# A change to a kernel

A Trainium2 kernel in raw Bass. Each change is traced through the code before it is run; then its result is given, and at the end why.

## The inputs

From the reference program:

~~~python
D_MODEL = 1024
BATCH = 1
SEQ = 256
DEPTH = 2
N_MIXERS = 2
SSM_GROUP = 16
SSM_GROUPS = D_MODEL // SSM_GROUP
SSM_STATE = 64
ATTN_HEADS = 8
ATTN_HD = D_MODEL // ATTN_HEADS // 2
Q_BLOCK = 128
REL_BUCKETS = 32
REL_MAX_EXACT = REL_BUCKETS // 2
REL_MAX_DIST = 128
D_FF = 2816
N_EXPERTS = 8
TOP_K = 2
RMS_EPS = 1e-6
N_SSM_LAYERS = (DEPTH + 1) // 2
N_ATTN_LAYERS = DEPTH // 2
N_DENSE_LAYERS = (DEPTH + 1) // 2
N_MOE_LAYERS = DEPTH // 2
kernel_name = "hybrid_s5_diffattn_moe_trunk"
_drawn_inputs = setup_inputs
def setup_inputs(seed: int = 0) -> dict:
    key = jax.random.key(seed)
    ks = jax.random.split(key, 24)
    nrm = jax.random.normal
    D, G, P, C, F, E = D_MODEL, SSM_GROUPS, SSM_STATE, SSM_GROUP, D_FF, N_EXPERTS
    NA, NB, ND, NM = N_SSM_LAYERS, N_ATTN_LAYERS, N_DENSE_LAYERS, N_MOE_LAYERS
    a_im0 = jnp.pi * jnp.arange(P, dtype=jnp.float32)
    return {
        "x": nrm(ks[0], (BATCH, SEQ, D), jnp.float32),
        "norm_mix_g": 1.0 + 0.01 * nrm(ks[1], (DEPTH, D)),
        "norm_ffn_g": 1.0 + 0.01 * nrm(ks[2], (DEPTH, D)),
        "final_norm_g": 1.0 + 0.01 * nrm(ks[3], (D,)),
        "ssm_a_re": -0.5 + 0.01 * nrm(ks[4], (NA, G, P)),
        "ssm_a_im": a_im0 + 0.01 * nrm(ks[5], (NA, G, P)),
        "ssm_log_dt": jax.random.uniform(ks[6], (NA, G), minval=math.log(1e-3), maxval=math.log(1e-1)),
        "ssm_b_re": nrm(ks[7], (NA, G, P, C)) * (2 * C) ** -0.5,
        "ssm_b_im": nrm(ks[8], (NA, G, P, C)) * (2 * C) ** -0.5,
        "ssm_c_re": nrm(ks[9], (NA, G, C, P)) * (2 * P) ** -0.5,
        "ssm_c_im": nrm(ks[10], (NA, G, C, P)) * (2 * P) ** -0.5,
        "ssm_d": nrm(ks[11], (NA, D)),
        "ssm_w_glu": nrm(ks[12], (NA, D, 2 * D)) * D ** -0.5,
        "attn_w_qkv": nrm(ks[13], (NB, D, 3 * D)) * D ** -0.5,
        "attn_lambda_q1": 0.1 * nrm(ks[14], (NB, ATTN_HD)),
        "attn_lambda_k1": 0.1 * nrm(ks[15], (NB, ATTN_HD)),
        "attn_lambda_q2": 0.1 * nrm(ks[16], (NB, ATTN_HD)),
        "attn_lambda_k2": 0.1 * nrm(ks[17], (NB, ATTN_HD)),
        "attn_subln_g": 1.0 + 0.01 * nrm(ks[18], (NB, 2 * ATTN_HD)),
        "attn_w_o": nrm(ks[19], (NB, D, D)) * D ** -0.5,
        "rel_bias": 0.5 * nrm(ks[20], (REL_BUCKETS, ATTN_HEADS)),
        "ffn_w_gate_up": nrm(ks[21], (ND, D, 2 * F)) * D ** -0.5,
        "ffn_w_down": nrm(ks[22], (ND, F, D)) * F ** -0.5,
        "moe_router": nrm(jax.random.fold_in(ks[23], 0), (NM, D, E)) * D ** -0.5,
        "moe_w_gate_up": nrm(jax.random.fold_in(ks[23], 1), (NM, E, D, 2 * F)) * D ** -0.5,
        "moe_w_down": nrm(jax.random.fold_in(ks[23], 2), (NM, E, F, D)) * F ** -0.5,
    }
def setup_inputs(seed=0):
    import zlib
    import numpy as np
    out = dict(_drawn_inputs(seed))
    spreads = {}
    factors = {'norm_mix_g': 5.277,
     'final_norm_g': 36.128,
     'ssm_a_re': 64.0,
     'attn_lambda_q1': 5.042,
     'attn_subln_g': 27.02,
     'norm_ffn_g': 2.949}
    for name, (base, spread) in spreads.items():
        noise = np.random.default_rng([zlib.crc32(name.encode()), seed]).standard_normal(out[name].shape)
        drawn = base * np.exp(spread * noise) if base else spread * noise
        out[name] = __import__('jax').numpy.asarray(drawn.astype(out[name].dtype))
    for name, factor in factors.items():
        out[name] = (out[name] * factor).astype(out[name].dtype)
    return out
~~~

## The kernel

This version passes the check below. Parts that the changes do not touch are left out, as marked.

~~~python
import math
from contextlib import ExitStack
import concourse.bass as bass
from concourse import mybir
F32 = mybir.dt.float32
F32R = mybir.dt.float32r
I32 = mybir.dt.int32
U32 = mybir.dt.uint32
ALU = mybir.AluOpType
ACT = mybir.ActivationFunctionType
AX = mybir.AxisListType
P = 128
D = 1024
DC = D // P
SEQ = 256
TC = SEQ // P
EPS = 1e-6
BANK = 512
G = 64
C = 16
ST = 64
CH = P // C
NCH = SEQ // CH
PAIRS = G // 2
QP = 8
# ... lines 26 to 28 left out
H = 8
HD = 64
# ... lines 31 to 38 left out
FH = 256
# ... lines 40 to 43 left out
RAW_SLOTS = 11
PART_SLOTS = 6
GLU_BLOCKS = 2 * D // BANK
# ... lines 47 to 50 left out
FIRST_FFN = 2 * GLU_BLOCKS
# ... lines 52 to 73 left out
def trunk(nc, x, norm_mix_g, norm_ffn_g, final_norm_g, ssm_a_re, ssm_a_im, ssm_log_dt, ssm_b_re,
# ... lines 75 to 77 left out
    ctx = ExitStack()
    with ctx:
        def sem(name):
            return ctx.enter_context(nc.semaphore(name))
        def sbuf_in(stack):
            return lambda name, shape, dt=F32: stack.enter_context(nc.sbuf_tensor(name, shape, dt))
        sb = sbuf_in(ctx)
        x_res = sb("x_res", [P, TC, D])
        ident = sb("ident", [P, P])
# ... lines 87 to 94 stand in the diff
        beside.close()
        sc = sbuf_in(beside)("sc", [P, 2, 2, 3 * P])
        probs = sbuf_in(beside)("probs", [P, 2, 3 * P])
        pT = sbuf_in(beside)("pT", [P, 2, 3 * P])
        beside.close()
        final_gain = sbuf_in(beside)("final_gain", [P, D])
        beside.close()
        hT_hi = sb("hT_hi", [P, DC, SEQ], F32R)
        hT_lo = sb("hT_lo", [P, DC, SEQ], F32R)
        raw = [None] * RAW_SLOTS
        EARLY = 2
        for r in range(EARLY):
            raw[r] = sb(f"raw{r}", [P, TILE])
# ... lines 108 to 135 left out
        bt = (sbuf_in(bt_stack)("bt", [P, 2, QP, P]),
              x_res[:, :, :].rearrange("p c d -> p (c d)").rearrange("p (r i s) -> p r i s", r=2, i=QP))
        bt_stack.close()
        y64 = ss("y64", [2 * NCH, 2, CH, P])
        toep = ss("toep", [P, 2, 2 * QP, P])
        state_diag = ss("state_diag", [P, 2, PAIRS, 2, NCH])
        x_stack = ExitStack()
        x32 = sbuf_in(x_stack)("x32", [NCH, CH, D])
        h32 = sbuf_in(x_stack)("h32", [NCH, G, CH, C])
        x_stack.close()
        gk = ss("gk", [P, ROUNDS, 2, QP, KP, C])
        xin = ss("xin", [P, 2, PAIRS, NCH])
        state = ss("state", [P, 2, PAIRS, NCH])
# ... lines 149 to 162 stand in the diff
        asm = sa("asm", [P, 2, 16])
        lam_in = sa("lam_in", [P, 4, HD])
        lam = sa("lam", [P, 8])
        sub_gain = sa("sub_gain", [P, 1])
        osq = sa("osq", [P, TC, H])
        sqscr = sa("sqscr", [P, 2, P])
        rel_stack = ExitStack()
        relrow = sbuf_in(rel_stack)("relrow", [P, H, RELW])
# ... lines 171 to 177 stand in the diff
        sm = sbuf_in(moe_stack)
        xeT_hi = sm("xeT_hi", [P, DC, P], F32R)
        xeT_lo = sm("xeT_lo", [P, DC, P], F32R)
# ... lines 181 to 183 left out
        ye = sm("ye", [P, D])
        router = sm("router", [P, DC, E])
# ... lines 186 to 193 left out
        def bank(b, n=1):
            return ps[:, b * BANK:(b + n) * BANK]
        SCATTER_BANKS = (4, 5, 1, 3)
        rel_scratch = nc.dram_tensor("rel_scratch", [P, H * RELW], F32, kind="Internal")
        x32_in, xres_in = sem("x32_in"), sem("xres_in")
        prep_in, bc_in, b_in, c_in = sem("prep_in"), sem("bc_in"), sem("b_in"), sem("c_in")
        gain_in, const_in = sem("gain_in"), sem("const_in")
        raw_in = [sem(f"raw_in{r}") for r in range(RAW_SLOTS)]
        hi_ready, lo_wide, lo_down, part_used = (
            sem("hi_ready"), sem("lo_wide"), sem("lo_down"), sem("part_used"))
        pool_const, pool_step = sem("pool_const"), sem("pool_step")
        dve_step, act_step = sem("dve_step"), sem("act_step")
        pe_prep, act_prep = sem("pe_prep"), sem("act_prep")
        dve_prep, coef_ready = sem("dve_prep"), sem("coef_ready")
        u_ps, u_sb = sem("u_ps"), sem("u_sb")
        h_ready, zeroed = sem("h_ready"), sem("zeroed")
        bp_re, bp_im, bt_ps, bt_sb = sem("bp_re"), sem("bp_im"), sem("bt_ps"), sem("bt_sb")
        xin_ps, xin_sb = sem("xin_ps"), sem("xin_sb")
        gk_re, gk_im, kern_ps, kern_sb = sem("gk_re"), sem("gk_im"), sem("kern_ps"), sem("kern_sb")
        toep_in, inside_done = sem("toep_in"), sem("inside_done")
        bb_diag_ready, state_top, state_bottom = sem("bb_diag_ready"), sem("state_top"), sem("state_bottom")
# ... lines 215 to 223 stand in the diff
        qkv_sb = sem("qkv_sb")
        table_in, rel_filled, rel_out, bias_in, lam_ready = (
            sem("table_in"), sem("rel_filled"), sem("rel_out"), sem("bias_in"), sem("lam_ready"))
        sc_ps, sc_sb, max_done, exp_done, probs_ready = (
            sem("sc_ps"), sem("sc_sb"), sem("max_done"), sem("exp_done"), sem("probs_ready"))
        pT_ps, pT_sb, o_ps, osq_done, o_sb = sem("pT_ps"), sem("pT_sb"), sem("o_ps"), sem("osq_done"), sem("o_sb")
        oT_ps, oT_gained, wo_add = sem("oT_ps"), sem("oT_gained"), sem("wo_add")
# ... lines 231 to 243 stand in the diff
        gu_w = ffn_w_gate_up[0].rearrange("(dc p) n -> p dc n", p=P)
        dn_w = ffn_w_down[0].rearrange("(j fc p) n -> j p fc n", p=P, fc=2)
        egu_w = moe_w_gate_up[0].rearrange("e (dc p) n -> e p dc n", p=P)
# ... lines 247 to 249 left out
        def static_counts(n):
            p = min(max(n - 2 * FIRST_FFN, 0), MIX_PARTS)
            return n - downs_before(p), downs_before(p)
        class Pass:
# ... lines 254 to 256 left out
            def add(self, per_pass, n):
# ... lines 258 to 286 left out
        def split_hi(act_e, at, p):
# ... lines 288 to 291 left out
            nc.scalar.activation(hi[at.slot(p)][:, :], raw[r][:, cols], ACT.Copy).then_inc(hi_ready, 1)
# ... lines 293 to 299 left out
        def _(sp):
# ... lines 301 to 304 left out
            sp.dma_start(x32[:, :, :], x[0].rearrange("(n t) d -> n t d", t=CH)).then_inc(x32_in, 16)
            sp.dma_start(gain_raw[:, :, :], norm_mix_g[0:1, :].rearrange("o (g c) -> g o c", c=C).to_broadcast(
                [G, CH, C])).then_inc(bc_in, 16)
            sp.dma_start(skip_raw[:, :, :], ssm_d[0].rearrange("(h i c) -> i h c", h=2, c=C)).then_inc(bc_in, 16)
            for r, src in enumerate((ssm_c_re, ssm_c_im)):
                for h in range(2):
                    sp.dma_start(c_raw[:, r, :, h, :], src[0][h * PAIRS:(h + 1) * PAIRS].rearrange(
                        "g c p -> (g c) p").rearrange("(k r) p -> r k p", r=P)).then_inc(c_in, 16)
            for r, src in enumerate((ssm_b_re, ssm_b_im)):
# ... lines 314 to 321 stand in the diff
                if halves:
                    return raw[r][:, :].rearrange("p (dc two w) -> p dc two w", dc=4, two=2)
                return raw[r][:, :].rearrange("p (dc w) -> p dc w", dc=4)
            def load_tile(r, src, down_tile, halves):
                dst = tile_dst(r, down_tile, halves)
                for k in range(2):
                    if down_tile or not halves:
                        part = slice(k * dst.shape[1] // 2, (k + 1) * dst.shape[1] // 2)
                        sp.dma_start(dst[:, part, :], src[:, part, :]).then_inc(raw_in[r], 16)
                    else:
                        sp.dma_start(dst[:, :, k, :], src[:, :, k, :]).then_inc(raw_in[r], 16)
            def halves_src(src, width, block, half):
                return src.rearrange("p dc (two w) -> p dc two w", two=2)[
# ... lines 335 to 341 left out
            def load_static(n):
                if n >= RAW_SLOTS:
                    wides, downs = static_counts(2 * (n - RAW_SLOTS + 1))
                    if Before.is_down(2 * (n - RAW_SLOTS)):
# ... lines 346 to 349 left out
                if n < FIRST_FFN:
                    src = halves_src(glu_w, D, n // 2, n % 2)
                elif n < FIRST_QKV:
                    src, down_tile = mixer_src(gu_w, lambda j: dn_w[j], n - FIRST_FFN)
                else:
# ... lines 355 to 360 stand in the diff
            sp.dma_start(x_res[:, :, :], x[0].rearrange("(c p) d -> p c d", p=P)).then_inc(xres_in, 16)
            sp.wait_ge(zeroed, 1)
            for q in range(0, ROUNDS, 2):
# ... lines 364 to 366 left out
                for s in range(CH):
                    for h in range(2):
                        sp.dma_start(toep[s * C:(s + 1) * C, h, :, s * C:P],
                                     kern[h * C:(h + 1) * C, :, 0:P - s * C]).then_inc(toep_in, 16)
# ... lines 371 to 376 stand in the diff
                sp.dma_start(lam_in[:, k, :], src.to_broadcast([P, HD])).then_inc(table_in, 16)
            sp.dma_start(sub_gain[:, :], attn_subln_g.rearrange("o d -> d o"),
                         allow_slow_non_contiguous=True).then_inc(table_in, 16)
            for n in range(FIRST_FFN, FIRST_QKV):
                load_static(n)
# ... lines 382 to 392 stand in the diff
                load_static(n)
            def load_expert_tile(at, e, t):
                last = 2 * (t - RAW_SLOTS)
# ... lines 396 to 401 left out
                src, down_tile = mixer_src(egu_w[bass.ds(e, 1)].rearrange("o p dc n -> (o p) dc n"),
                                           lambda j: edn_w[bass.ds(e, 1), j].rearrange("o p fc n -> (o p) fc n"), t)
                load_tile(at.raw(2 * t)[0], src, down_tile, True)
# ... lines 405 to 414 left out
            sp.wait_ge(pT_sb, H)
            sp.dma_start(router[:, :, :], moe_router[0].rearrange("(dc p) e -> p dc e", p=P)).then_inc(router_in, 16)
# ... lines 417 to 425 left out
            sp.dma_start(final_gain[:, :], final_norm_g.unsqueeze(0).to_broadcast([P, D])).then_inc(const_in, 16)
            for c in range(TC):
                sp.wait_ge(final_ready, c + 1)
                sp.dma_start(out[0, c * P:(c + 1) * P, :], xn[:, c, :]).then_inc(out_done, 16)
            sp.wait_ge(out_done, 16 * TC)
        @block.gpsimd
        def _(pool):
            n_step = [0]
            def step(ins):
# ... lines 435 to 440 stand in the diff
            step(pool.memset(ones[:, :], 1.0))
            pool.affine_select(out=upto[:, :], in_=ones[:, :], compare_op=ALU.is_ge, fill=0.0,
                               base=0, pattern=[[1, P]], channel_multiplier=-1).then_inc(pool_const, 1)
            pool.iota(slot_no[:, :], [[1, P]], base=0, channel_multiplier=0,
                      allow_small_or_imprecise_dtypes=True).then_inc(pool_const, 3)
# ... lines 446 to 450 left out
            t = tmp_p[:, 0:POOL_PAIRS * CH * C].rearrange("p (i s c) -> p i s c", i=POOL_PAIRS, s=CH)
            for q in range(ROUNDS):
# ... lines 453 to 461 left out
                pool.tensor_tensor(o, o, t, ALU.add).then_inc(bp_im, 1)
# ... lines 463 to 503 left out
        def _(act_e):
            n_step = [0]
            def step(ins):
                n_step[0] += 1
                ins.then_inc(act_step, 1)
# ... lines 509 to 519 stand in the diff
            activation(prep[:, 1, :], prep[:, 0, :], ACT.Exp).then_inc(act_prep, 1)
            activation(prep[:, 3, :], prep[:, 2, :], ACT.Sin, scale=0.5).then_inc(act_prep, 1)
            activation(prep[:, 4, :], prep[:, 2, :], ACT.Sin).then_inc(act_prep, 1)
            act_e.wait_ge(x32_in, 16)
            for s in range(CH):
                ins = activation(uT[0:NCH, 0:NCH, :].rearrange("p a b -> p (a b)"), x32[:, s, :], ACT.Square,
# ... lines 526 to 533 stand in the diff
            ins.then_inc(h_ready, 1)
            act_e.wait_ge(pe_prep, 1)
            for r in range(2):
                o = lambda z: z[:, r, :, :].rearrange("p i c -> p (i c)")
                activation(o(c_neg), bank(4 + r), ACT.Copy, scale=-1.0)
                activation(o(c_q), bank(4 + r), ACT.Copy).then_inc(act_prep, 1)
            act_e.wait_ge(dve_prep, 2)
            act_e.wait_ge(zeroed, 1)
            for h in range(2):
                part = slice(h * ST, (h + 1) * ST)
                activation(bb_diag[part, :, :, h, :].rearrange("p r i c -> p (r i) c"),
                           bb[part, :, :, :].rearrange("p r i c -> p (r i) c"), ACT.Copy).then_inc(bb_diag_ready, 1)
            def chunk_inputs(q):
                act_e.wait_ge(xin_ps, q + 1)
                src = bank(4 + 2 * (q % 2), 2).rearrange("p (r i v n) -> p r i v n", r=2, i=QP, v=2)
                for h in range(2):
                    part = slice(h * ST, (h + 1) * ST)
                    for r in range(2):
                        activation(xin[part, r, q * QP:(q + 1) * QP, :], src[part, r, :, h, :],
                                   ACT.Copy).then_inc(xin_sb, 1)
            for q in range(ROUNDS):
                if q >= 2:
                    act_e.wait_ge(xin_ps, q - 1)
                for b in range(4):
                    act_e.wait_ge(bt_ps, 4 * q + b + 1)
                    activation(bt[q % 2].rearrange("p r i s -> p (r i s)")[:, b * BANK:(b + 1) * BANK],
                               bank(b), ACT.Copy).then_inc(bt_sb, 1)
# ... lines 561 to 563 left out
            def responses(q):
                if q >= 2:
                    act_e.wait_ge(toep_in, 16 * 2 * CH)
                for b in range(2):
                    act_e.wait_ge(kern_ps, 2 * q + b + 1)
                    activation(kern[:, q % 2 * QP + 4 * b:q % 2 * QP + 4 * b + 4, :].rearrange("p i k -> p (i k)"),
                               bank(4 + b)[0:2 * C, :], ACT.Copy).then_inc(kern_sb, 1)
# ... lines 571 to 573 left out
            for q in range(ROUNDS):
                activation(state_diag[0:ST, :, q * QP:(q + 1) * QP, 0, :], state[0:ST, :, q * QP:(q + 1) * QP, :],
                           ACT.Copy).then_inc(state_top, 1)
            for b in range(4):
# ... lines 578 to 581 left out
                for k in range(2):
                    activation(hT_hi[:, b + 4 * k, :].rearrange("p (n t) -> p t n", t=CH),
                               out_t.rearrange("p (t h n) -> p h t n", t=CH, h=2)[:, k],
                               ACT.Copy).then_inc(hi_sides, 1)
            for p in range(PART_SLOTS):
                split_hi(act_e, Before, p)
            for n in range(GLU_BLOCKS):
                for p in range(4):
                    if p == 3:
                        act_e.wait_ge(part_used, 4 * n + 4)
                        for c in range(TC):
                            if n >= 1:
# ... lines 594 to 616 stand in the diff
                    if j < J:
                        for p in range(w_part(j), w_part(j) + 4):
                            if p == w_part(j) + 3:
                                act_e.wait_ge(part_used, at.parts(p + 1))
                                for c in range(at.nb):
                                    activation(gate[:, c, :], bank(c)[:, 0:FH], ACT.Silu).then_inc(silu_done, 1)
# ... lines 623 to 628 left out
                    if j < J:
                        for c in range(at.nb):
                            act_e.wait_ge(actT_ps, at.items(at.nb * j + c + 1))
                            activation(actT_hi[:, c, :], bank(2 + c)[:, 0:2 * P], ACT.Copy).then_inc(actT_hi_ready, 1)
# ... lines 633 to 639 left out
            for n in range(QKV_BLOCKS):
# ... lines 641 to 643 left out
                for m in range(4 if n < 4 else TC):
                    if n < 4:
                        o, src = (qT, kT)[n // 2][:, 4 * (n % 2) + m, :], bank(4 * (n % 2) + m)[:, 0:SEQ]
                    else:
                        o, src = v[:, m, (n - 4) * BANK:(n - 3) * BANK], bank(4 * (n % 2) + m)
                    activation(o, src, ACT.Copy, scale=HD ** -0.5 if n < 2 else 1.0).then_inc(qkv_sb, 1)
            def head_tail(h):
# ... lines 651 to 653 left out
                activation(pT[:, h % 2, :], bank(4 + h % 2)[:, 0:3 * P], ACT.Copy).then_inc(pT_sb, 1)
                act_e.wait_ge(o_ps, h + 1)
                for qb in range(2):
                    activation(sqscr[:, qb, :], bank(6 + h % 2)[:, qb * P:(qb + 1) * P], ACT.Square,
                               accum_out=osq[:, qb, h:h + 1]).then_inc(osq_done, 1)
            for h in range(H):
                act_e.wait_ge(max_done, h + 1)
                for m in range(2):
                    for qb in range(2):
                        cols = slice(0, P) if qb == 0 else slice(P, 3 * P)
                        k = 2 * qb + m
                        activation(sc[:, h % 2, m, cols], sc[:, h % 2, m, cols], ACT.Exp,
                                   bias=asm[:, h % 2, k:k + 1], accum_out=asm[:, h % 2, 4 + k:5 + k]
                                   ).then_inc(exp_done, 1)
                if h >= 1:
# ... lines 669 to 675 stand in the diff
                c, k = divmod(u, 2)
                activation(bank(u), bank(u), ACT.Copy, scale=sub_gain[:, :]).then_inc(oT_gained, 1)
                act_e.wait_ge(oT_gained, u + 1)
                activation(hT_hi[:, 4 * k:4 * k + 4, c * P:(c + 1) * P],
                           bank(u).rearrange("p (dc t) -> p dc t", dc=4), ACT.Copy).then_inc(hi_sides, 1)
            for p in range(4 * WO_BLOCKS):
                split_hi(act_e, Before, 2 * FIRST_WO + p + PART_SLOTS)
            squares(wo_add, lambda c: 4)
            round_hT()
            act_e.wait_ge(top_diff, 1)
# ... lines 686 to 692 stand in the diff
                at = Pass(it)
                def finish():
                    act_e.wait_ge(pgT_ps, it + 1)
                    activation(pick_gateT[:, :, :].rearrange("p c t -> p (c t)"), bank(3)[:, 0:TC * P],
                               ACT.Copy).then_inc(pgT_sb, 1)
                    act_e.wait_ge(part_used, at.parts(MIX_PARTS))
                    for k in range(2):
                        activation(ye[:, k * HALF:(k + 1) * HALF], bank(4 + k), ACT.Copy).then_inc(ye_sb, 1)
# ... lines 701 to 709 left out
                    expert(it)
            for c in range(TC):
# ... lines 712 to 718 stand in the diff
            def step(ins):
                n_step[0] += 1
                ins.then_inc(dve_step, 1)
                dve.wait_ge(dve_step, n_step[0])
# ... lines 723 to 733 stand in the diff
            ai = a_raw[:, 1, :, :]
            arf, aif = (z.rearrange("p h s -> p (h s)") for z in (ar, ai))
            dtb = dt_[:, :].unsqueeze(2).to_broadcast([PAIRS, 2, ST])
# ... lines 737 to 740 left out
            step(ts(w(5), w(2), 1.0 / (2.0 * math.pi), 12582912.0, mul, add))
            step(ts(w(5), w(5), -12582912.0, None, add))
            c1, c2 = 6.28125, 0.0019340515136718750
            c3 = 2.0 * math.pi - c1 - c2
            for part in (c1, c2, c3):
                step(stt(w(2), w(5), -part, w(2), mul, add))
# ... lines 747 to 749 left out
            tt(w(6), w(6), w(7), add).then_inc(dve_prep, 1)
            dve.wait_ge(dve_prep, 1)
            step(dve.reciprocal(w(6), w(6)))
            dve.wait_ge(act_prep, 4)
            step(tt(w(3), w(3), w(3), mul))
            step(ts(w(3), w(3), -2.0, 1.0, mul, add))
            step(tt(w(8), w(1), w(3), mul))
            step(tt(w(9), w(1), w(4), mul))
            step(ts(w(7), w(8), -1.0, None, add))
            step(tt(w(10), w(7), arf, mul))
            step(tt(w(12), w(9), aif, mul))
            step(tt(w(10), w(10), w(12), add))
            step(tt(w(10), w(10), w(6), mul))
            step(tt(w(11), w(9), arf, mul))
# ... lines 764 to 773 stand in the diff
            step(tt(eye2[:, :], ident[0:2 * C, 0:C], ident[0:2 * C, C:2 * C], add))
            tt(skip[:, :, :], eye2[:, :].unsqueeze(1).to_broadcast([2 * C, PAIRS, C]),
               bank(6)[0:2 * C, P + G:P + G + PAIRS].unsqueeze(2).to_broadcast([2 * C, PAIRS, C]), mul)
# ... lines 777 to 779 left out
            for n in (1, 2, 4):
                lo, hi = slice(1, n + 1), slice(n + 1, 2 * n + 1)
                t = tmp_v[:, 0:n * PAIRS].rearrange("p (k i) -> p k i", k=n)
                by = lambda r: pw[:, r, n:n + 1, :].to_broadcast([P, n, PAIRS])
# ... lines 784 to 803 left out
            tt(bb[:, 1, :, :], bb[:, 1, :, :], t, add).then_inc(dve_prep, 1)
# ... lines 805 to 823 left out
            for b in range(4):
                dve.wait_ge(u_ps, b + 1)
                tt(uT[:, b * C:(b + 1) * C, :], bank(b).rearrange("p (g n) -> p g n", g=C),
                   gain_u[:, b * C:(b + 1) * C].unsqueeze(2).to_broadcast([P, C, NCH]), mul).then_inc(u_sb, 1)
# ... lines 828 to 856 left out
            def lo_of_output(q):
                dve.wait_ge(hi_sides, 2 * (q + 1))
                for k in range(2):
                    o = lambda z: z[:, q + 4 * k, :].rearrange("p (n t) -> p t n", t=CH)
                    tt(o(hT_lo), bank(6 + q % 2).rearrange("p (t h n) -> p h t n", t=CH, h=2)[:, k],
                       o(hT_hi).bitcast(F32), sub).then_inc(lo_sides, 1)
# ... lines 863 to 879 left out
            for n in range(GLU_BLOCKS):
                for p in range(4):
                    if p == 3:
                        for c in range(TC):
# ... lines 884 to 886 left out
                            tt(x_res[:, c, n * FH:(n + 1) * FH], x_res[:, c, n * FH:(n + 1) * FH], gate[:, c, :],
                               add).then_inc(glu_add, 1)
# ... lines 889 to 891 left out
            def lo_of_side(o, full, rounded):
                n_side[0] += 1
                dve.wait_ge(hi_sides, n_side[0])
                tt(o, full, rounded.bitcast(F32), sub).then_inc(lo_sides, 1)
            def mixer_pass(at, between):
                for j in range(J + 1):
                    if j < J:
                        for p in range(w_part(j), w_part(j) + 4):
                            if p == w_part(j) + 3:
                                for c in range(at.nb):
                                    dve.wait_ge(silu_done, at.items(at.nb * j + c + 1))
                                    tt(act[:, c, :], gate[:, c, :], bank(c)[:, FH:2 * FH], mul).then_inc(act_ready, 1)
# ... lines 904 to 909 left out
                    if j < J:
                        for c in range(at.nb):
                            dve.wait_ge(actT_hi_ready, at.items(at.nb * j + c + 1))
                            tt(actT_lo[:, c, :], bank(2 + c)[:, 0:2 * P], actT_hi[:, c, :].bitcast(F32),
                               sub).then_inc(actT_lo_ready, 1)
# ... lines 915 to 930 stand in the diff
                                   bank(4 * c + half).rearrange("p (dc t) -> p dc t", dc=4),
                                   hT_hi[:, 4 * half:4 * half + 4, c * P:(c + 1) * P])
                n_norm[0] += 1
            norm()
            def lambda_products(j):
                if j == 4:
                    dve.wait_ge(table_in, 96)
                    for k in range(2):
                        step(tt(sqscr[:, k, 0:HD], lam_in[:, 2 * k, :], lam_in[:, 2 * k + 1, :], mul))
                    dve.tensor_reduce(lam[:, 0:2], sqscr[:, :, 0:HD], AX.X, add).then_inc(lam_ready, 1)
            mixer_pass(Pass(), lambda_products)
            for c in range(TC):
                dve.wait_ge(part_used, 2 * FIRST_QKV)
                for k in range(2):
                    o = x_res[:, c, k * HALF:(k + 1) * HALF]
                    tt(o, o, bank(4 + 2 * c + k), add).then_inc(ffn_add, 1)
# ... lines 947 to 950 left out
            ts(sub_gain[:, :], sub_gain[:, :], 1.0 - LAMBDA_INIT, None, mul).then_inc(lam_ready, 1)
# ... lines 952 to 954 left out
            def scores(h):
# ... lines 956 to 961 left out
                tt(s[:, :, P:3 * P], scores_ps[:, :, P:3 * P], bias[:, h, :].unsqueeze(1).to_broadcast([P, 2, 2 * P]),
                   add).then_inc(sc_sb, 1)
# ... lines 964 to 969 left out
                ts(st[:, 0:4], st[:, 0:4], -1.0, None, mul).then_inc(max_done, 1)
            def combine(h):
# ... lines 972 to 977 left out
                for qb in range(2):
                    cols = slice(0, P) if qb == 0 else slice(P, 3 * P)
                    step(ts(probs[:, h % 2, cols], sc[:, h % 2, 0, cols], st[:, 8 + 2 * qb:9 + 2 * qb], None, mul))
                    ins = stt(probs[:, h % 2, cols], sc[:, h % 2, 1, cols], st[:, 9 + 2 * qb:10 + 2 * qb],
                              probs[:, h % 2, cols], mul, add)
                ins.then_inc(probs_ready, 1)
            def head_out(h):
                dve.wait_ge(osq_done, 2 * (h + 1))
                dve.tensor_copy(qT[:, h, :], bank(6 + h % 2)[:, 0:2 * P]).then_inc(o_sb, 1)
            scores(0)
            for h in range(H):
                if h + 1 < H:
                    scores(h + 1)
                if h >= 2:
                    head_out(h - 2)
# ... lines 993 to 999 stand in the diff
                tt(o, o, osq[:, c, :].unsqueeze(2).to_broadcast([P, H, P]), mul).then_inc(o_scaled, 1)
            for u in range(4):
                c, k = divmod(u, 2)
                lo_of_side(hT_lo[:, 4 * k:4 * k + 4, c * P:(c + 1) * P], bank(u).rearrange("p (dc t) -> p dc t", dc=4),
                           hT_hi[:, 4 * k:4 * k + 4, c * P:(c + 1) * P])
            for n in range(WO_BLOCKS):
                for p in range(4):
                    split_lo(dve, Before, 2 * FIRST_WO + 4 * n + p + PART_SLOTS)
                for c in range(TC):
                    o = x_res[:, c, n * BANK:(n + 1) * BANK]
                    tt(o, o, bank(4 + n * TC + c), add).then_inc(wo_add, 1)
# ... lines 1011 to 1021 left out
            tt(sel, first, second, add).then_inc(sel_ready, 1)
# ... lines 1023 to 1035 left out
            step(ts(key[:, :, 0:E], key[:, :, 0:E], -1.0, None, add))
            dve.tensor_scalar(key[:, :, E:2 * E], key[:, :, 0:E], -float(P), None, add)
            step(dve.tensor_reduce(passes[:, 0:1], bank(7)[:, TC * E:(TC + 1) * E], AX.X, ALU.max))
            step(ts(passes[:, 1:2], passes[:, 0:1], float(P), 1.0, ALU.is_gt, add))
            dve.tensor_copy(passes_i[:, :], passes[:, 1:2]).then_inc(routed, 1)
            def pick_tokens(it):
                for c in range(TC):
# ... lines 1043 to 1052 stand in the diff
            def expert(it):
                def picks(j):
                    if j == 4:
                        for c in range(TC):
                            ts(pick_gate[:, c, :], slot_no[:, :], key[:, c, bass.ds(it, 1)],
                               gates[:, c, bass.ds(it, 1)], ALU.is_equal, mul).then_inc(gate_pick_ready, 1)
# ... lines 1059 to 1061 left out
                for u, b in enumerate(SCATTER_BANKS):
                    c, k = divmod(u, 2)
                    o = x_res[:, c, k * HALF:(k + 1) * HALF]
                    dve.wait_ge(scat_ps, it * 4 + (u + 1))
                    tt(o, o, bank(b), add).then_inc(scat_add, 1)
# ... lines 1067 to 1070 left out
                expert(it)
            n_pass = dve.value_load(passes_i[0:1, 0:1], min_val=1, max_val=2)
            with dve.If(n_pass > 1):
# ... lines 1074 to 1081 stand in the diff
        def _(pe):
            mm = pe.matmul
            def transpose(o, i, n=P):
                return pe.transpose(o, i, ident[0:n, 0:n])
            pe.wait_ge(pool_const, CONSTS)
# ... lines 1087 to 1090 left out
            ins.then_inc(pe_prep, 1)
            pe.wait_ge(coef_ready, 1)
            for k in range(4):
                transpose(bank(6)[:, k * PAIRS:(k + 1) * PAIRS], prep[:, 8 + k, :], PAIRS)
            pe.wait_ge(bc_in, 32)
# ... lines 1096 to 1103 stand in the diff
                ins = transpose(bank(b)[:, k * NCH:(k + 1) * NCH], h32[:, g, :, :].rearrange("n s c -> n (s c)"), NCH)
                if k == C - 1:
                    ins.then_inc(u_ps, 1)
# ... lines 1107 to 1153 left out
            def inside(q):
                pe.wait_ge(toep_in, 16 * 2 * CH * (q // 2 + 1))
# ... lines 1156 to 1177 left out
            def mixer_out_T(q):
                pe.wait_ge(y_sb, 2 * (q + 1))
                if q >= 2:
                    pe.wait_ge(lo_sides, 2 * (q - 1))
# ... lines 1182 to 1209 left out
            def token_blocks(at, p0, outs, side):
                for p in range(4):
                    w = part_ready(at, p0 + p)
                    for d in range(2):
                        dc = 2 * p + d
# ... lines 1215 to 1218 left out
            def hT_block(dc, c):
                return both(hT, every, dc, slice(c * P, (c + 1) * P))
            pe.wait_ge(lo_sides, 2 * ROUNDS)
# ... lines 1222 to 1226 left out
            def norm_transposes():
                k = n_norm[0]
                for c in range(TC):
# ... lines 1230 to 1236 stand in the diff
                    if j < J:
                        token_blocks(at, w_part(j), [bank(c) for c in range(at.nb)], side)
                    if j == J:
                        finish()
                    if j >= 1:
                        pe.wait_ge(actT_hi_ready, at.items(at.nb * j))
                        pe.wait_ge(actT_lo_ready, at.items(at.nb * j))
                        for f in range(2):
                            w = part_ready(at, d_part(j - 1) + f)
                            for c in range(at.nb):
                                a = both((actT_hi, actT_lo), every, c, slice(f * P, (f + 1) * P))
# ... lines 1248 to 1259 left out
            pe.wait_ge(lo_sides, 2 * ROUNDS + 4)
# ... lines 1261 to 1263 left out
            pe.wait_ge(lo_sides, 2 * ROUNDS + 8)
            for n in range(QKV_BLOCKS):
# ... lines 1266 to 1272 left out
                for p in range(4):
                    w = part_ready(Before, p0 + p)
                    for d in range(2):
                        dc = 2 * p + d
# ... lines 1277 to 1281 left out
            def score_products(h):
                if h == 0:
                    pe.wait_ge(qkv_sb, 4 * 4 + 2 * TC)
                if h >= 2:
                    pe.wait_ge(sc_sb, h - 1)
                for m in range(2):
                    part = slice(m * HD, (m + 1) * HD)
                    o = bank(2 * (h % 2) + m)
                    mm(o[:, 0:P], qT[part, h, 0:P], kT[part, h, 0:P], start=True, stop=True)
                    ins = mm(o[:, P:3 * P], qT[part, h, P:2 * P], kT[part, h, :], start=True, stop=True)
                ins.then_inc(sc_ps, 1)
# ... lines 1293 to 1306 stand in the diff
                o = bank(6 + h % 2)
                head = slice(h * P, (h + 1) * P)
# ... lines 1309 to 1311 left out
            pe.wait_ge(o_scaled, TC)
# ... lines 1313 to 1317 left out
            pe.wait_ge(lo_sides, 2 * ROUNDS + 12)
# ... lines 1319 to 1322 left out
            pe.wait_ge(lo_sides, 2 * ROUNDS + 16)
# ... lines 1324 to 1337 left out
            def gather(n_pick):
                pe.wait_ge(pick_ready, n_pick)
                for dc in range(DC):
# ... lines 1341 to 1343 left out
                    if dc % 4 == 3:
                        ins.then_inc(gather_ps, 1)
            def expert(it):
                def finish():
                    pe.wait_ge(gate_pick_ready, it * TC + TC)
# ... lines 1349 to 1351 left out
                pe.wait_ge(xeT_hi_ready, it * 2 + 2)
                pe.wait_ge(xeT_lo_ready, it * 2 + 2)
# ... lines 1354 to 1389 left out
~~~

## The check

Each version is built for the chip and then run in the instruction-level simulator with its race detector on. The run must end, and the outputs must be finite and agree with the reference within bounds. A version can fail by a data race, a semaphore race, a deadlock, NaN or inf, wrong values, a read of memory that it has not written, or a refusal by the build. The simulator fills memory that was never written with NaN and refuses most reads of bytes that still belong to an earlier tile.

## Change 1, to the kernel above

~~~diff
--- before.py
+++ after.py
@@ -87,8 +87,7 @@
         ones = sb("ones", [P, P])
         upto = sb("upto", [P, P])
         slot_no = sb("slot_no", [P, P])
-        gain_rows = sb("gain_rows", [3 * DC, P])
-        gain = sb("gain", [P, 3, DC])
+        eps = sb("eps", [P, 1])
         small = sb("small", [P, 64])
         beside = ExitStack()
         bp = sbuf_in(beside)("bp", [P, 2, 2, QP, CH, C])
@@ -149,14 +148,19 @@
         kern = ss("kern", [2 * C, 2 * QP, P])
         ssm_stack.close()
         xn = sb("xn", [P, TC, D])
+        gain = sb("gain", [P, D])
         for r in range(EARLY, RAW_SLOTS):
             raw[r] = sb(f"raw{r}", [P, TILE])
         hi = [sb(f"hi{k}", [P, PART], F32R) for k in range(PART_SLOTS)]
         lo = [sb(f"lo{k}", [P, PART], F32R) for k in range(PART_SLOTS)]
-        gate = sb("gate", [P, 2, FH])
-        act = sb("act", [P, 2, FH])
-        actT_hi = sb("actT_hi", [P, 2, 2 * P], F32R)
-        actT_lo = sb("actT_lo", [P, 2, 2 * P], F32R)
+        mixer_stack = ExitStack()
+        sx = sbuf_in(mixer_stack)
+        gate = sx("gate", [P, 2, FH])
+        act = sx("act", [P, 2, FH])
+        actT_hi = sx("actT_hi", [P, 2, 2 * P], F32R)
+        actT_lo = sx("actT_lo", [P, 2, 2 * P], F32R)
+        mixer_stack.close()
+        v = sb("v", [P, TC, D])
         attn_stack = ExitStack()
         sa = sbuf_in(attn_stack)
         table = sa("table", [P, BUCKETS, H])
@@ -171,7 +175,6 @@
         rel_stack.close()
         qT = sa("qT", [P, H, SEQ])
         kT = sa("kT", [P, H, SEQ])
-        v = sa("v", [P, TC, D])
         bias = xn[:, :, :].rearrange("p c d -> p (c d)").rearrange("p (h k) -> p h k", h=H)
         attn_stack.close()
         moe_stack = ExitStack()
@@ -215,9 +218,9 @@
         state_ready, y_ps, y_sb = sem("state_ready"), sem("y_ps"), sem("y_sb")
         yT_ps, gelu_done = sem("yT_ps"), sem("gelu_done")
         glu_sig, glu_add = sem("glu_sig"), sem("glu_add")
-        ms_ready, rms_ready, o_scaled = sem("ms_ready"), sem("rms_ready"), sem("o_scaled")
+        rms_ready, rms_inv, o_scaled = sem("rms_ready"), sem("rms_inv"), sem("o_scaled")
         sq_done, xn_ready, hT_ps = sem("sq_done"), sem("xn_ready"), sem("hT_ps")
-        hT_gained, hi_sides, lo_sides = sem("hT_gained"), sem("hi_sides"), sem("lo_sides")
+        hi_sides, lo_sides = sem("hi_sides"), sem("lo_sides")
         silu_done, act_ready = sem("silu_done"), sem("act_ready")
         actT_ps, actT_hi_ready, actT_lo_ready = sem("actT_ps"), sem("actT_hi_ready"), sem("actT_lo_ready")
         ffn_add = sem("ffn_add")
@@ -231,13 +234,13 @@
         router_in, logit_ps, top_diff, top_exp, sel_ready, cnt_ps, routed = (
             sem("router_in"), sem("logit_ps"), sem("top_diff"), sem("top_exp"), sem("sel_ready"),
             sem("cnt_ps"), sem("routed"))
-        pick_ready, gate_pick_ready, gather_ps, xe_gained, xeT_hi_ready, xeT_lo_ready = (
-            sem("pick_ready"), sem("gate_pick_ready"), sem("gather_ps"), sem("xe_gained"),
+        pick_ready, gate_pick_ready, gather_ps, xeT_hi_ready, xeT_lo_ready = (
+            sem("pick_ready"), sem("gate_pick_ready"), sem("gather_ps"),
             sem("xeT_hi_ready"), sem("xeT_lo_ready"))
         pgT_ps, pgT_sb, ye_sb, scat_ps, scat_add = (
             sem("pgT_ps"), sem("pgT_sb"), sem("ye_sb"), sem("scat_ps"), sem("scat_add"))
         final_ready, out_done = sem("final_ready"), sem("out_done")
-        CONSTS = 5
+        CONSTS = 6
         glu_w = ssm_w_glu[0].rearrange("(dc p) n -> p dc n", p=P)
         qkv_w = attn_w_qkv[0].rearrange("(dc p) n -> p dc n", p=P)
         wo_w = attn_w_o[0].rearrange("(dc p) n -> p dc n", p=P)
@@ -314,8 +317,6 @@
                 for h in range(2):
                     sp.dma_start(b_raw[h * ST:(h + 1) * ST, r, :, :],
                                  src[0][h * PAIRS:(h + 1) * PAIRS].rearrange("i p c -> p i c")).then_inc(b_in, 16)
-            for k, src in enumerate((norm_ffn_g[0], norm_mix_g[1], norm_ffn_g[1])):
-                sp.dma_start(gain_rows[k * DC:(k + 1) * DC, :], src.rearrange("(c p) -> c p", p=P)).then_inc(gain_in, 16)
             def tile_dst(r, down_tile, halves):
                 if down_tile:
                     return raw[r][:, :].rearrange("p (fc n) -> p fc n", fc=2)
@@ -355,6 +356,8 @@
                     w, m = (qkv_w, n - FIRST_QKV) if n < FIRST_WO else (wo_w, n - FIRST_WO)
                     src = w[:, 4 * (m % 2):4 * (m % 2) + 4, m // 2 * BANK:(m // 2 + 1) * BANK]
                 load_tile(n % RAW_SLOTS, src, down_tile, halves)
+            def load_gain(src):
+                sp.dma_start(gain[:, :], src.to_broadcast([P, D])).then_inc(gain_in, 16)
             for n in range(EARLY):
                 load_static(n)
             sp.wait_ge(xin_ps, ROUNDS)
@@ -371,6 +374,8 @@
             sp.wait_ge(yT_ps, 4)
             for n in range(EARLY, FIRST_FFN):
                 load_static(n)
+                if n == RAW_SLOTS:
+                    load_gain(norm_ffn_g[0:1, :])
             sp.dma_start(table[:, :, :], rel_bias.rearrange("b h -> (b h)").unsqueeze(0).to_broadcast(
                 [P, BUCKETS * H])).then_inc(table_in, 16)
             for k, src in enumerate((attn_lambda_q1, attn_lambda_k1, attn_lambda_q2, attn_lambda_k2)):
@@ -382,11 +387,14 @@
                 if n == FIRST_FFN + RAW_SLOTS:
                     sp.wait_ge(rel_filled, 1)
                     sp.dma_start(rel_scratch.ap(), relrow[:, :, :]).then_inc(rel_out, 16)
+                    sp.wait_ge(xn_ready, TC)
+                    load_gain(norm_mix_g[1:2, :])
             for n in range(FIRST_QKV, FIRST_WO):
                 load_static(n)
                 if n == FIRST_QKV + RAW_SLOTS - 3:
                     sp.wait_ge(rel_out, 16)
-                    sp.wait_ge(hT_ps, 2 * TC)
+                    sp.wait_ge(hT_ps, 2 * 2 * TC)
+                    load_gain(norm_ffn_g[1:2, :])
                     sp.dma_start(bias[:, :, :], bass.AP(rel_scratch, P - 1, [[H * RELW - 1, P], [RELW, H], [1, 2 * P]])
                                  ).then_inc(bias_in, 16)
             for n in range(FIRST_WO, FIRST_MOE):
@@ -435,6 +443,7 @@
                 n_step[0] += 1
                 ins.then_inc(pool_step, 1)
                 pool.wait_ge(pool_step, n_step[0])
+            pool.memset(eps[:, :], EPS).then_inc(pool_const, 1)
             step(pool.memset(ident[:, :], 0.0))
             pool.affine_select(out=ident[:, :], in_=ident[:, :], compare_op=ALU.not_equal, fill=1.0,
                                base=0, pattern=[[-1, P]], channel_multiplier=1).then_inc(pool_const, 1)
@@ -509,11 +518,8 @@
                 act_e.wait_ge(act_step, n_step[0])
             def activation(*a, **k):
                 return nc.scalar.activation(*a, **k)
-            n_root = [0]
-            def root(ms):
-                n_root[0] += 1
-                act_e.wait_ge(ms_ready, n_root[0])
-                activation(ms, ms, ACT.Sqrt).then_inc(rms_ready, 1)
+            def root(ms, width):
+                activation(ms, ms, ACT.Sqrt, scale=1.0 / width, bias=eps[0:ms.shape[0], :]).then_inc(rms_ready, 1)
             act_e.wait_ge(prep_in, 48)
             activation(dt_[:, :], log_dt[:, :], ACT.Exp).then_inc(act_prep, 1)
             act_e.wait_ge(dve_prep, 1)
@@ -526,8 +532,9 @@
                                  accum_out=small[0:NCH, s:s + 1])
                 ins.then_inc(sq_done, 1)
                 act_e.wait_ge(sq_done, s + 1)
-            root(small[0:NCH, 0:CH])
-            act_e.wait_ge(rms_ready, 1)
+            act_e.wait_ge(pool_const, CONSTS)
+            root(small[0:NCH, 0:CH], D)
+            act_e.wait_ge(rms_inv, 1)
             for s in range(CH):
                 ins = activation(h32[:, :, s, :], x32[:, s, :].rearrange("n (g c) -> n g c", g=G), ACT.Copy,
                                  scale=small[0:NCH, s:s + 1])
@@ -594,23 +601,23 @@
                                 act_e.wait_ge(glu_add, TC * (n - 1) + c + 1)
                             activation(gate[:, c, :], bank(2 * (n % 2) + c)[:, FH:2 * FH], ACT.Sigmoid).then_inc(glu_sig, 1)
                     split_hi(act_e, Before, 4 * n + p + PART_SLOTS)
+            n_squares = [0]
             def squares(ready, value):
                 for c in range(TC):
                     act_e.wait_ge(ready, value(c))
                     activation(xn[:, c, :], x_res[:, c, :], ACT.Square,
                                accum_out=small[:, 8 + c:9 + c]).then_inc(sq_done, 1)
-                root(small[:, 8:8 + TC])
+                n_squares[0] += TC
+                act_e.wait_ge(sq_done, CH + n_squares[0])
+                root(small[:, 8:8 + TC], D)
             n_hT = [0]
-            def round_side(side, ps_banks, ready):
-                for k in range(2):
-                    act_e.wait_ge(ready[0], ready[1](k))
-                    activation(side(k), ps_banks(k), ACT.Copy).then_inc(hi_sides, 1)
             def round_hT():
                 base = 2 * TC * n_hT[0]
                 for c in range(TC):
-                    round_side(lambda k: hT_hi[:, 4 * k:4 * k + 4, c * P:(c + 1) * P],
-                               lambda k: bank(4 * c + k).rearrange("p (dc t) -> p dc t", dc=4),
-                               (hT_gained, lambda k: base + 2 * c + k + 1))
+                    for k in range(2):
+                        act_e.wait_ge(hT_ps, base + 2 * c + k + 1)
+                        activation(hT_hi[:, 4 * k:4 * k + 4, c * P:(c + 1) * P],
+                                   bank(4 * c + k).rearrange("p (dc t) -> p dc t", dc=4), ACT.Copy).then_inc(hi_sides, 1)
                 n_hT[0] += 1
             def mixer_pass(at, finish):
                 for j in range(J + 1):
@@ -669,7 +676,8 @@
                     act_e.wait_ge(osq_done, 2 * (h - 1))
                     head_tail(h - 1)
             head_tail(H - 1)
-            root(osq[:, :, :].rearrange("p c h -> p (c h)"))
+            act_e.wait_ge(osq_done, 2 * H)
+            root(osq[:, :, :].rearrange("p c h -> p (c h)"), 2 * HD)
             act_e.wait_ge(lam_ready, 3)
             for u in range(4):
                 act_e.wait_ge(oT_ps, u + 1)
@@ -686,7 +694,7 @@
             activation(rt[:, :, 4, 0], rt[:, :, 3, 0], ACT.Exp).then_inc(top_exp, 1)
             def gathered(n):
                 for k in range(2):
-                    act_e.wait_ge(xe_gained, 2 * n + (k - 1))
+                    act_e.wait_ge(gather_ps, 2 * n + (k - 1))
                     activation(xeT_hi[:, 4 * k:4 * k + 4, :], bank(6 + k).rearrange("p (dc s) -> p dc s", dc=4),
                                ACT.Copy).then_inc(xeT_hi_ready, 1)
             def expert(it):
@@ -712,7 +720,8 @@
                 act_e.wait_ge(scat_add, n_pass * (4 * E))
                 activation(xn[:, c, :], x_res[:, c, :], ACT.Square,
                            accum_out=small[:, 8 + c:9 + c]).then_inc(sq_done, 1)
-            root(small[:, 8:8 + TC])
+            act_e.wait_ge(sq_done, CH + TC * 4)
+            root(small[:, 8:8 + TC], D)
         @block.vector
         def _(dve):
             n_step = [0]
@@ -723,11 +732,11 @@
             tt, ts, stt = dve.tensor_tensor, dve.tensor_scalar, dve.scalar_tensor_tensor
             mul, add, sub = ALU.mult, ALU.add, ALU.subtract
             n_rms = [0]
-            def inverse_mean(ms, width):
-                step(ts(ms, ms, 1.0 / width, EPS, mul, add))
-                dve.reciprocal(ms, ms).then_inc(ms_ready, 1)
+            def invert(rms):
                 n_rms[0] += 1
                 dve.wait_ge(rms_ready, n_rms[0])
+                dve.reciprocal(rms, rms).then_inc(rms_inv, 1)
+                dve.wait_ge(rms_inv, n_rms[0])
             dve.wait_ge(prep_in, 48)
             dve.wait_ge(act_prep, 1)
             ar = a_raw[:, 0, :, :]
@@ -764,10 +773,8 @@
             step(tt(w(12), w(7), aif, mul))
             step(tt(w(11), w(11), w(12), sub))
             tt(w(11), w(11), w(6), mul).then_inc(coef_ready, 1)
-            dve.wait_ge(sq_done, CH)
-            inverse_mean(small[0:NCH, 0:CH], D)
-            dve.wait_ge(pe_prep, 3)
-            step(dve.tensor_copy(gain[:, :, :].rearrange("p k c -> p (k c)"), bank(7)[:, 0:3 * DC]))
+            invert(small[0:NCH, 0:CH])
+            dve.wait_ge(pe_prep, 2)
             step(dve.tensor_copy(coef4[:, :, :].rearrange("p k i -> p (k i)"), bank(6)[:, 0:4 * PAIRS]))
             dve.tensor_copy(gain_u[:, :], bank(6)[:, P:P + G])
             dve.wait_ge(pool_const, CONSTS)
@@ -915,16 +922,10 @@
                         between(j)
             def norm():
                 k = n_norm[0]
-                dve.wait_ge(sq_done, CH + TC * (k + 1))
-                inverse_mean(small[:, 8:8 + TC], D)
+                dve.wait_ge(gain_in, 16 * (k + 1))
+                invert(small[:, 8:8 + TC])
                 for c in range(TC):
-                    ts(xn[:, c, :], x_res[:, c, :], small[:, 8 + c:9 + c], None, mul).then_inc(xn_ready, 1)
-                for c in range(TC):
-                    dve.wait_ge(hT_ps, TC * k + c + 1)
-                    for half in range(2):
-                        o = bank(4 * c + half).rearrange("p (dc t) -> p dc t", dc=4)
-                        tt(o, o, gain[:, k, 4 * half:4 * half + 4].unsqueeze(2).to_broadcast([P, 4, P]),
-                           mul).then_inc(hT_gained, 1)
+                    stt(xn[:, c, :], x_res[:, c, :], small[:, 8 + c:9 + c], gain[:, :], mul, mul).then_inc(xn_ready, 1)
                 for c in range(TC):
                     for half in range(2):
                         lo_of_side(hT_lo[:, 4 * half:4 * half + 4, c * P:(c + 1) * P],
@@ -993,7 +994,7 @@
                 combine(h)
             head_out(H - 2)
             head_out(H - 1)
-            inverse_mean(osq[:, :, :].rearrange("p c h -> p (c h)"), 2 * HD)
+            invert(osq[:, :, :].rearrange("p c h -> p (c h)"))
             dve.wait_ge(o_sb, H)
             for c in range(TC):
                 o = qT[:, :, c * P:(c + 1) * P]
@@ -1043,10 +1044,6 @@
                     ts(pick[:, c, :], slot_no[:, :], key[:, c, bass.ds(it, 1)], None, ALU.is_equal).then_inc(pick_ready, 1)
             def gathered(n):
                 for k in range(2):
-                    dve.wait_ge(gather_ps, 2 * n + (k - 1))
-                    o = bank(6 + k).rearrange("p (dc s) -> p dc s", dc=4)
-                    tt(o, o, gain[:, 2, 4 * k:4 * k + 4].unsqueeze(2).to_broadcast([P, 4, P]), mul).then_inc(xe_gained, 1)
-                for k in range(2):
                     dve.wait_ge(xeT_hi_ready, 2 * n + (k - 1))
                     tt(xeT_lo[:, 4 * k:4 * k + 4, :], bank(6 + k).rearrange("p (dc s) -> p dc s", dc=4),
                        xeT_hi[:, 4 * k:4 * k + 4, :].bitcast(F32), sub).then_inc(xeT_lo_ready, 1)
@@ -1074,8 +1071,7 @@
                 with dve.Fori(E, 2 * E) as it:
                     expert(it)
             dve.wait_ge(const_in, 16)
-            dve.wait_ge(sq_done, CH + TC * 4)
-            inverse_mean(small[:, 8:8 + TC], D)
+            invert(small[:, 8:8 + TC])
             for c in range(TC):
                 stt(xn[:, c, :], x_res[:, c, :], small[:, 8 + c:9 + c], final_gain[:, :], mul, mul).then_inc(final_ready, 1)
         @block.tensor
@@ -1096,8 +1092,6 @@
             transpose(bank(6)[:, P:P + G], gain_raw[:, :, :].rearrange("g s c -> g (s c)"), G)
             transpose(bank(6)[0:2 * C, P + G:P + G + PAIRS], skip_raw[:, :, :].rearrange("i h c -> i (h c)"),
                       PAIRS).then_inc(pe_prep, 1)
-            pe.wait_ge(gain_in, 48)
-            transpose(bank(7)[:, 0:3 * DC], gain_rows[:, :], 3 * DC).then_inc(pe_prep, 1)
             pe.wait_ge(h_ready, 1)
             for g in range(G):
                 b, k = divmod(g, C)
@@ -1230,7 +1224,8 @@
                     pe.wait_ge(xn_ready, TC * k + c + 1)
                     for dc in range(DC):
                         ins = transpose(bank(4 * c, 2)[:, dc * P:(dc + 1) * P], xn[:, c, dc * P:(dc + 1) * P])
-                    ins.then_inc(hT_ps, 1)
+                        if dc % 4 == 3:
+                            ins.then_inc(hT_ps, 1)
                 n_norm[0] += 1
             def mixer_pass(at, side, finish):
                 for j in range(J + 1):
@@ -1293,14 +1288,14 @@
             score_products(0)
             score_products(1)
             for h in range(H):
+                if h + 2 < H:
+                    score_products(h + 2)
                 pe.wait_ge(probs_ready, h + 1)
                 if h >= 2:
                     pe.wait_ge(pT_sb, h - 1)
                 for k in range(3):
                     ins = transpose(bank(4 + h % 2)[:, k * P:(k + 1) * P], probs[:, h % 2, k * P:(k + 1) * P])
                 ins.then_inc(pT_ps, 1)
-                if h + 2 < H:
-                    score_products(h + 2)
                 pe.wait_ge(pT_sb, h + 1)
                 if h >= 2:
                     pe.wait_ge(o_sb, h - 1)
~~~

### Trace

**Step 1. Hunks in order.**
1. `gain_rows` and `gain [P,3,DC]` go; `eps [P,1]` is new.
2. `gain [P,D]` is allocated after `xn`. `gate`, `act`, `actT_hi`, `actT_lo` move into `mixer_stack`, which closes; `v` is allocated next.
3. `v` leaves `attn_stack`.
4. `ms_ready` becomes `rms_inv`; `hT_gained` and `xe_gained` go; `CONSTS` is 6.
5. SP: three row loads go; `load_gain` is called at `n == RAW_SLOTS`, after `xn_ready >= TC`, and after `hT_ps >= 8`.
6. Pool: `memset(eps)` increments `pool_const`.
7. ACT: `root` does Sqrt with scale and `bias=eps`, behind `sq_done`, `osq_done` or `pool_const` waits. `round_hT` waits on `hT_ps`, `gathered` on `gather_ps`.
8. DVE: `invert` takes the reciprocal after `rms_ready`; the `pe_prep` wait drops to 2; `norm` applies `gain` through `stt`; the PSUM gain multiplies go.
9. PE: the gain transpose goes; `hT_ps` increments twice per `c`; `score_products(h + 2)` moves ahead of `probs_ready`.

**Step 2. Counts.** The visible `pool_const` increments are eps 1, ident 1, upto 1, iota 3, total 6, equal to `CONSTS`. `pe_prep` keeps two increments, so `wait_ge(pe_prep, 2)` covers the bank 6 transposes. `GLU_BLOCKS` = 2048/512 = 4, so `FIRST_FFN` = 8.

**Step 3. Does the first `load_gain` run?** The hunk places it here:
`for n in range(EARLY, FIRST_FFN): load_static(n); if n == RAW_SLOTS: load_gain(norm_ffn_g[0:1, :])`.
`EARLY` = 2, `FIRST_FFN` = 8, so `n` takes 2, 3, 4, 5, 6, 7. `RAW_SLOTS` = 11 is never reached.

The constants need a check against the passing code. The ACT loop runs `for n in range(GLU_BLOCKS): for p in range(4)`, 16 parts; `static_counts` uses `2 * FIRST_FFN` = 16 parts, two per tile. `halves_src(glu_w, D, n // 2, n % 2)` for n < 8 gives four blocks, and DVE adds `n * FH` columns, 4 × 256 = 1024 = D. All of these agree with `FIRST_FFN` = 8. The first `load_gain` is therefore never emitted, and only two loads exist: `gain_in` reaches at most 32.

**Step 4. Where do the two remaining loads sit?** The second is in `for n in range(FIRST_FFN, FIRST_QKV)` at `n == FIRST_FFN + RAW_SLOTS` = 19, after `sp.wait_ge(rel_filled, 1)` and `sp.wait_ge(xn_ready, TC)`. The third sits at `FIRST_QKV + 8`, after `hT_ps >= 8`, later on the same SP stream. No other printed line increments `gain_in`; the diff removes the three old loads that did.

**Step 5. Norm 0 on DVE.** `norm()` with k = 0 begins `dve.wait_ge(gain_in, 16 * (k + 1))`, that is `gain_in >= 16`. The only printed increment of `xn_ready` is the `stt(...).then_inc(xn_ready, 1)` after that wait in the same function. SP reaches its first real `load_gain` only after `xn_ready >= 2`. The cycle:
- DVE waits `gain_in >= 16`, value 0.
- SP waits `xn_ready >= 2` (or earlier, on `rel_filled` or a raw-slot wait in `load_static`), value 0.
- PE waits `xn_ready >= 1` in `norm_transposes`; ACT waits `hT_ps >= 1` in `round_hT`.

No engine can advance either semaphore. This holds on every schedule. Even with the cycle broken, norm 2 needs `gain_in >= 48`, above the maximum of 32. The run hangs at the first FFN norm, unless something earlier stops it.

**Step 6. Build.** Sqrt with immediate scale and a `[n,1]` SBUF bias starting at partition 0 is the ACTIVATE form the Trainium skill describes in "ScalarE: Activation LUTs". `stt` has two SBUF tensors and an SBUF pointer scalar, all from partition 0. The broadcast source `to_broadcast([P, D])` repeats only on the source side.

Space per partition: removed 512 + 96 bytes, added `eps` 4 bytes and `gain` 4096. The mixer tiles are 4 × 2048 = 8192 bytes, and `v` is 8192 bytes over the same range. The non-overlapped base is thus +4 KiB, while `attn_stack` shrinks by 8 KiB. The `moe_stack` contents are left out, so the total cannot be formed; a refusal is possible but not shown.

**Step 7. The first norm, before the hang.** ACT waits `sq_done >= s + 1` after each Square, then `pool_const >= 6`, so `small[0:32, 0:8]` and `eps` are complete before Sqrt. `pool_const` reaches 6 only when all four increments land. DVE `invert` waits `rms_ready >= 1`, writes the reciprocal, increments `rms_inv`; ACT waits `rms_inv >= 1` before using it as scale. DVE reaches `invert` after `coef_ready`, which needs only `act_prep >= 4`, given before the Squares, so no cycle forms here. The value 1/sqrt(ms/D + eps) matches the old sqrt(1/(ms/D + eps)).

**Step 8. Waits lost with the removed blocks before the hang.** DVE dropped `pe_prep >= 3` and a copy from bank 7; the bank 6 copies need only the second increment, attached to the last bank 6 transpose, and matmuls complete in program order per "PSUM — Partial Sum Buffer". ACT reads banks 4 and 5 at that time, different banks. PE dropped `gain_in >= 48`, which guarded only the removed transpose. In `squares` for norm 0, ACT waits `sq_done >= 8 + 2` before Sqrt, so that read is ordered.

The Pool `memset(eps)` touches separate bytes from the next `memset(ident)`.

**Step 9. Remaining places, all after the hang.**
- `round_hT`: `hT_ps` counts 4 per norm; index `2c + k + 1` matches dc 3 (bank 4c) and dc 7 (bank 4c + 1). PE then writes the other bank. DVE `lo_of_side` waits `hi_sides`.
- `v` aliases `gate`, `act`, `actT_*`: ACT writes `v` after the QKV products, which follow the FFN on PE; the ordering lines 641–643 are left out.
- `score_products(h + 2)` waits `sc_sb >= h + 1`; DVE gives that in `scores(h)` before `combine(h)`, and the score banks of parity h were read by `scores(h)`. This closes on `pe.wait_ge(sc_sb, h - 1)` with argument h + 2.
- `gathered`: ACT waits `gather_ps`, DVE follows `xeT_hi_ready`, so bank 6 + k is read in turn; `xn` already carries the gain.

None of these is executed before step 5.

**Step 10. Forecast.** The section up to the GLU is ordered by the lines in steps 7 and 8. The first fault met, certain on every schedule, is the missing first `load_gain`: `n == RAW_SLOTS` is never true in `range(2, 8)`, so DVE waits on `gain_in` while SP waits on `xn_ready`. A space refusal would come earlier but is only possible. The version is expected to deadlock at the first FFN norm.

Verdict before the run: it deadlocks (chance of passing: 2 in 100).

### Result

The version deadlocked.

~~~text
DeadlockException: Deadlock detected!
simulate(): machine quiescent with 53 timeline(s) still parked — deadlock:
  core 0 I-1511: parked on SemWait { wait: SyncWait { sync_type: semaphore, id: 119, ant_name: Some("hi_ready"), wait_mode: sem_ge_imm, wait_value: Some(25), wait_reg: None }, receive_overhead_ns: 35 }
  core 0 I-163: parked on SemWait { wait: SyncWait { sync_type: semaphore, id: 161, ant_name: Some("xn_ready"), wait_mode: sem_ge_imm, wait_value: Some(2), wait_reg: None }, receive_overhead_ns: 0 }
  core 0 I-1988: parked on SemWait { wait: SyncWait { sync_type: semaphore, id: 162, ant_name: Some("hT_ps"), wait_mode: sem_ge_imm, wait_value: Some(1), wait_reg: None }, receive_overhead_ns: 8 }
[cut]
~~~

## Trying a fix

Steps 3 and 5 found it. I-163, parked on `xn_ready` 2, is SP before its second load; I-1988, on `hT_ps` 1, is ACT in `round_hT`. A first load likely must follow `yT_ps >= 4`, and it has to precede that wait; `n == EARLY` does both.

~~~diff
--- before.py
+++ after.py
@@ -375,5 +375,5 @@
             for n in range(EARLY, FIRST_FFN):
                 load_static(n)
-                if n == RAW_SLOTS:
+                if n == EARLY:
                     load_gain(norm_ffn_g[0:1, :])
             sp.dma_start(table[:, :, :], rel_bias.rearrange("b h -> (b h)").unsqueeze(0).to_broadcast(
~~~

At `n == EARLY` the loop emits one load, so the three loads raise `gain_in` to 48. The later two stay behind `xn_ready >= 2` and `hT_ps >= 8`, after the previous gain was read. `gain` lies where `raw[2]` lay in the old SSM overlay, likely freed by the same `yT_ps` wait. No space is added. The risk is a later fault in attention or the experts, whose left-out lines the deadlock kept from running. Chance of passing: 84 in 100.

The patched version passed the check.

The run confirms that with `n == EARLY` all waits are met and the outputs agree; the patched version was not run on a chip. This cures the fault: the missing load is emitted, no wait is added and nothing of the change is given up. That the load "must follow `yT_ps >= 4`" rests on the overlay with partly left-out SSM tensors; no earlier place was tried. The printed lines show no other place to mend.

## Why change 1 failed

The rule comes from the code: a wait can never be met when the increment it awaits is not emitted, or is issued only behind a wait on what the waiter produces only afterwards. Before the change, the three row loads stood early in the SP stream, outside any test of `n` and ahead of every printed SP wait on a norm's output, so `gain_in` could reach 48 without waiting for any norm.

A chip would hang too (not run): the Trainium skill, "Debugging Trainium Hangs", names unsatisfiable semaphore waits as a cause of hangs.

The trace in hindsight. Steps 3 and 5 decided it, and they hold.

Step 5 left open where SP stops; the try placed it at `sp.wait_ge(xn_ready, TC)`. Step 6's space doubt is settled: the version built. Its "+4 KiB" is wrong by its own figures: 4096 + 4 bytes added less 608 removed is 3492 bytes, on which nothing turned. The second shortfall in step 5, 48 needed against 32, has the same cause; the patched version emits three loads and does not have it. Step 9's `v` aliasing rested on left-out lines. The patched version keeps that aliasing and passed with the race detector on, though the lines that order it are not printed.

To carry over. When a change puts an instruction that increments a semaphore behind a test inside a Python loop, evaluate the loop's range in numbers and confirm that the test fires. Then count the emitted increments against the largest value waited on for that semaphore, and check that each one can be issued before the wait that needs it: none may stand behind a wait on what the waiter produces only afterwards.
